# Encoder layer: dilated attention, bidirectional gated linear attention, gated feed-forward network

A Trainium2 kernel in Tile, and a series of changes to it. Each change is traced through the code, then its result is given.

`pa_phase` walks 16 steps `(s, g)`; in each, every 128-row tile gets 24 matmuls (float32r high and low parts) into a `pj` tile, and even steps evacuate for dilated attention, odd ones for gated linear attention. Four calls of `tick()` per tile run delayed work that `later(n, fn)` queued, and attention advances as a generator between projection matmuls. `gates` computes the log gates and their cumulative sums in three such stages `a`, `b` and `c`, and stores the sums to `bcs`. `of_phase` then applies the output projection, partly interleaved with the tail of `pa_phase`, and the feed-forward network. PE runs in code order under `tc.manual_schedule`; the other engines are reordered, and all are ordered by data dependences and by tile slots, each given at a tile's first write and held until its last access.

## The inputs

The reference program's inputs, by name, type and shape:

~~~text
x_prompt: float32 [1, 512, 1024]
x_sample: float32 [1, 1024, 1024]
g_mix: float32 [1, 1024]
w_in: float32 [1, 1024, 3104]
w_gate_f: float32 [1, 16, 256]
b_gate_f: float32 [1, 256]
w_gate_b: float32 [1, 16, 256]
b_gate_b: float32 [1, 256]
g_gla: float32 [1, 128]
w_out: float32 [1, 1024, 1024]
g_ffn: float32 [1, 1024]
w_ffn_gate: float32 [1, 1024, 2816]
w_ffn_up: float32 [1, 1024, 2816]
w_ffn_down: float32 [1, 2816, 1024]
g_final: float32 [1024]
~~~

## The kernel

This version passes the check below.

~~~python
from contextlib import ExitStack
from collections import deque
import numpy as np
import concourse.bass as bass
from concourse import mybir
from concourse.masks import make_identity
F32 = mybir.dt.float32
R32 = mybir.dt.float32r
I32 = mybir.dt.int32
AF = mybir.ActivationFunctionType
ALU = mybir.AluOpType
D = 1024
EPS = 1e-6
SEQS = [(0, 1024), (1024, 512)]
PSUM = bass.MemoryType.PSUM
def f32(ap):
    return ap.bitcast(F32)
def pa_phase(tc, x, w_in, g_mix, w_z, b_z, g_gla, c_bias, c_rope, c_tri, c_msk, catT, bcs, ident):
    nc = tc.nc
    st = ExitStack()
    E = st.enter_context
    sr = ExitStack()
    ER = sr.enter_context
    cst = E(tc.tile_pool(name="pa_c", bufs=1))
    hp = ER(tc.tile_pool(name="pa_h", bufs=8, side="right"))
    wp = ER(tc.tile_pool(name="pa_w", bufs=11, side="right"))
    rp = E(tc.tile_pool(name="pa_raw", bufs=3))
    dp = ER(tc.tile_pool(name="pa_d", bufs=1, side="right"))
    gp = E(tc.tile_pool(name="pa_g", bufs=1))
    tp = E(tc.tile_pool(name="pa_t", bufs=2))
    sp = E(tc.tile_pool(name="pa_s", bufs=3))
    pp = E(tc.tile_pool(name="pa_p", bufs=2))
    sm = E(tc.tile_pool(name="pa_sm", bufs=4))
    pj = E(tc.tile_pool(name="ps_pj", bufs=2, space=PSUM))
    psc = E(tc.tile_pool(name="ps_sc", bufs=2, space=PSUM))
    ptr = E(tc.tile_pool(name="ps_tr", bufs=2, space=PSUM))
    pv_ = E(tc.tile_pool(name="ps_pv", bufs=1, space=PSUM))
    pgl = E(tc.tile_pool(name="ps_gl", bufs=1, space=PSUM))
    V, A, G, PE = nc.vector, nc.scalar, nc.gpsimd, nc.tensor
    mh = cst.tile([128, 1], F32, name="mh")
    one = cst.tile([128, 1], F32, name="one")
    gm = cst.tile([128, 8], F32, name="gm")
    gg = cst.tile([128, 1], F32, name="gg")
    bias = cst.tile([128, 1920], F32, name="bias")
    rope = cst.tile([128, 8, 32], F32, name="rope")
    msk = cst.tile([128, 128], I32, name="msk")
    tri = cst.tile([128, 258], R32, name="tri")
    bz = cst.tile([128, 512], F32, name="bz")
    wz = cst.tile([128, 512], R32, name="wz")
    rstd = cst.tile([128, 12], F32, name="rstd")
    rstd8 = cst.tile([128, 12], F32, name="rstd8")
    V.memset(mh, -0.5)
    V.memset(one, 1.0)
    A.preload_act_table_set("natural_log_exp_and_others")
    def load_consts():
        nc.sync.dma_start(gg, g_gla)
        nc.sync.dma_start(rope, c_rope)
        nc.sync.dma_start(msk, c_msk)
        r = rp.tile([128, 512], F32, tag="raw", name="triraw")
        nc.sync.dma_start(r[:, :258], c_tri)
        A.copy(tri, r[:, :258])
        nc.sync.dma_start(bz, b_z.partition_broadcast(128))
        r = rp.tile([128, 512], F32, tag="raw", name="wzraw")
        V.memset(r, 0.0)
        for i in range(4):
            for d in range(2):
                dst = r[32 * i + 16 * d:32 * i + 16 * d + 16].rearrange("p (h d c) -> p h d c", d=2, c=64)
                nc.sync.dma_start(dst[:, :, d], w_z[d].rearrange("p (h c) -> p h c", c=64))
        A.copy(wz, r)
        V.tensor_tensor(wz[64:128], r[64:128], f32(wz)[64:128], op=ALU.subtract)
        nc.sync.dma_start(bias, c_bias)
    now = [0]
    tasks = {}
    def later(n, fn):
        tasks.setdefault(now[0] + n, []).append(fn)
    hh, hl, xin = {}, {}, {}
    def x_load(s, t):
        T = SEQS[s][0] // 128 + t
        xr = sp.tile([128, D], F32, tag="sc", name="xr")
        nc.sync.dma_start(xr, x[T * 128:(T + 1) * 128, :])
        xin[s, t] = xr
    def x_prep(s, t):
        T = SEQS[s][0] // 128 + t
        xr = xin.pop((s, t))
        h = hp.tile([128, 8, 128], R32, tag="hh", name="hh")
        l = hp.tile([128, 8, 128], R32, tag="hl", name="hl")
        hh[s, t], hl[s, t] = h, l
        for j in range(2):
            p = psc.tile([128, 4, 128], F32, tag="sc", name="pxt")
            for k in range(4):
                PE.transpose(p[:, k, :], xr[:, (4 * j + k) * 128:(4 * j + k + 1) * 128], ident)
            js = slice(4 * j, 4 * j + 4)
            A.copy(h[:, js], p)
            V.tensor_tensor(l[:, js], p, f32(h[:, js]), op=ALU.subtract)
        ss = sm.tile([128, 1], F32, tag="ss", name="ss")
        A.activation(xr, xr, AF.Square, accum_out=ss)
        ms = sm.tile([128, 1], F32, tag="ms", name="ms")
        G.tensor_scalar(ms, ss, 1.0 / D, EPS, op0=ALU.mult, op1=ALU.add)
        G.tensor_tensor(rstd[:, T:T + 1], ms, mh, op=ALU.pow)
        G.tensor_scalar(rstd8[:, T:T + 1], rstd[:, T:T + 1], 0.125, 1.0, op0=ALU.mult, op1=ALU.mult)
    W = {}
    def load_w(s, g, k, r=None):
        n = 416 if g == 0 else 384
        if r is None:
            r = rp.tile([128, 512], F32, tag="raw", name="wraw")
        nc.sync.dma_start(r[:, :n], w_in[g][:, k, :])
        h = wp.tile([128, 416], R32, tag="wh", name="wh")
        l = wp.tile([128, 416], R32, tag="wl", name="wl")
        A.activation(h[:, :n], r[:, :n], AF.Copy, scale=gm[:, k:k + 1])
        V.scalar_tensor_tensor(l[:, :n], r[:, :n], gm[:, k:k + 1], f32(h)[:, :n], op0=ALU.mult, op1=ALU.subtract)
        W[s, g, k] = (h, l)
    hs = {}
    def gates(s, t, ps):
        t0, S = SEQS[s]
        T = t0 // 128 + t
        g = tp.tile([128, 128], F32, tag="g32", bufs=1, name="g32")
        A.activation(g.rearrange("p (a b) -> p a b", a=4), ps[:, None, 384:416].to_broadcast([128, 4, 32]),
                     AF.Copy, scale=rstd[:, T:T + 1])
        bz_, bl_ = (pp, "pth"), (pp, "ptl")
        if s == 0 and t == 2:
            bz_, bl_ = (gp, "gqT"), (gp, "gat")
        if s == 0 and t == 3:
            bz_, bl_ = (gp, "gv"), (gp, "gr")
        def a():
            p = ptr.tile([128, 512], F32, tag="tr", name="ptr")
            PE.transpose(p[:, :128], g, ident)
            gs = tp.tile([128, 128], R32, tag="gs", bufs=1, name="gs")
            A.copy(gs, p[:, :128])
            for r in (32, 96):
                V.tensor_tensor(gs[r:r + 32], p[r:r + 32, :128], f32(gs)[r:r + 32], op=ALU.subtract)
            later(2, lambda: b(gs))
        def b(gs):
            zt = bz_[0].tile([128, 2, 512], F32, tag=bz_[1], name="zt")
            z, m = zt[:, 0], zt[:, 1]
            at = bl_[0].tile([128, 2, 512], R32, tag=bl_[1], name="lat")
            ah, al = at[:, 0], at[:, 1]
            p = ptr.tile([128, 512], F32, tag="tr", name="ptr")
            PE.matmul(p, lhsT=gs, rhs=wz, start=True, stop=True)
            V.tensor_tensor(z, p, bz, op=ALU.add)
            V.tensor_scalar(m, z, 0.0, None, op0=ALU.min)
            V.scalar_tensor_tensor(z, m, 2.0, z, op0=ALU.mult, op1=ALU.subtract)
            A.activation(z, z, AF.Exp)
            A.activation(z, z, AF.Ln, bias=one)
            G.tensor_tensor(z, m, z, op=ALU.subtract)
            A.copy(ah, z)
            G.tensor_tensor(al, z, f32(ah), op=ALU.subtract)
            later(9 if s == 0 and t < 4 else 6, lambda: c(m, ah, al))
        def c(m, ah, al):
            p = ptr.tile([128, 512], F32, tag="tr", name="ptr")
            for d in range(2):
                v4 = lambda q: q.rearrange("p (h d c) -> p h d c", d=2, c=64)[:, :, d]
                PE.matmul(v4(p), lhsT=tri[:, 128 * d:128 * d + 128], rhs=v4(ah), start=True, stop=False)
                PE.matmul(v4(p), lhsT=tri[:, 128 * d:128 * d + 128], rhs=v4(al), start=False, stop=True)
            A.copy(m, p)
            nc.sync.dma_start(bcs[t0 + t * 128:t0 + t * 128 + 128, :], m)
            p = ptr.tile([128, 512], F32, tag="tr", name="ptr")
            for h in range(4):
                for i, q in enumerate((ah, al)):
                    PE.matmul(p[:, 2 * h:2 * h + 2], lhsT=q[:, 128 * h:128 * h + 128], rhs=tri[:, 256:258],
                              start=(i == 0), stop=(i == 1))
            V.tensor_copy(hs[s][:, :, t, :], p[:, :8].rearrange("p (h c) -> p h c", c=2))
            if t == 0:
                rho[s] = gp.tile([128, 4, 8], F32, tag="rho", name="rho")
            else:
                r = rho[s][:, :, t - 1]
                V.tensor_tensor(r, hs[s][:, :, t - 1, 1], hs[s][:, :, t, 0], op=ALU.add)
                A.activation(r, r, AF.Exp)
        later(1, a)
    rho = {}
    dil = {}
    def d_new(s, g):
        qk = dp.tile([128, 4, 1024], R32, tag="qk", name="qk")
        kl = dp.tile([128, 2, 1024], R32, tag="kl", name="kl")
        v = dp.tile([128, 8, 2, 128], R32, tag="v", name="v")
        dil[s, g] = (qk, kl, v)
    def d_evac(s, g, t, ps):
        T = SEQS[s][0] // 128 + t
        qk, kl, v = dil[s, g]
        a = tp.tile([128, 4, 2, 64], F32, tag="qk32", name="qk32")
        A.activation(a, ps[:, :256].rearrange("p (a d) -> p a d", d=64)[:, :, None, :].to_broadcast([128, 4, 2, 64]),
                     AF.Copy, scale=rstd[:, T:T + 1])
        a = a.rearrange("p a b d -> p (a b) d")
        pv3 = ps[:, 256:384].rearrange("p (h d) -> p h d", d=64)
        A.activation(v[:, t, :, 0:64], pv3, AF.Copy, scale=rstd[:, T:T + 1])
        V.scalar_tensor_tensor(v[:, t, :, 64:128], pv3, rstd[:, T:T + 1], f32(v[:, t, :, 0:64]),
                               op0=ALU.mult, op1=ALU.subtract)
        x16 = a[:, :, 0:16]
        u = tp.tile([128, 8, 16], F32, tag="ru", bufs=1, name="ru")
        w = tp.tile([128, 8, 16], F32, tag="rw", bufs=1, name="rw")
        cs = rope[:, t, :]
        R = G if s == 0 and g == 0 else V
        R.tensor_tensor(u, x16, cs[:, None, 0:16].to_broadcast([128, 8, 16]), op=ALU.mult)
        R.tensor_tensor(w[:, :, 0:8], a[:, :, 8:16], cs[:, None, 16:24].to_broadcast([128, 8, 8]), op=ALU.mult)
        R.tensor_tensor(w[:, :, 8:16], a[:, :, 0:8], cs[:, None, 24:32].to_broadcast([128, 8, 8]), op=ALU.mult)
        R.tensor_tensor(x16, u, w, op=ALU.add)
        def tr():
            p = ptr.tile([128, 4, 128], F32, tag="tr", name="ptr")
            for i in range(4):
                PE.transpose(p[:, i, :], a[:, 2 * i:2 * i + 2, :].rearrange("p a b -> p (a b)"), ident)
            sl = slice(t * 128, t * 128 + 128)
            A.copy(qk[:, :, sl], p)
            V.tensor_tensor(kl[:, :, sl], p[:, 2:4], f32(qk[:, 2:4, sl]), op=ALU.subtract)
            V.tensor_tensor(qk[64:128, 0:2, sl], p[64:128, 0:2], f32(qk[64:128, 0:2, sl]), op=ALU.subtract)
        later(4, tr)
    def attend(s, g):
        t0, S = SEQS[s]
        n = S // 128
        qk, kl, v = dil[s, g]
        units = [(h, t) for h in range(2) for t in range(n)]
        N = len(units)
        scs, pt = {}, {}
        def sc_(j):
            h, t = units[j]
            qs = qk[:, h, t * 128:t * 128 + 128]
            sc = sp.tile([128, 1024], F32, tag="sc", name="sc")
            mx = sm.tile([128, 2], F32, tag="mx", name="mx")
            for c in range(S // 512):
                p = psc.tile([128, 512], F32, tag="sc", name="psc")
                cs = slice(512 * c, 512 * c + 512)
                PE.matmul(p, lhsT=qs, rhs=qk[:, 2 + h, cs], start=True, stop=False)
                PE.matmul(p, lhsT=qs, rhs=kl[:, h, cs], start=False, stop=True)
                o = 896 - 128 * t + 512 * c
                V.tensor_tensor_reduce(sc[:, cs], p, bias[:, o:o + 512], scale=1.0, scalar=-3e38,
                                       op0=ALU.add, op1=ALU.max, accum_out=mx[:, c:c + 1])
            nm = sm.tile([128, 1], F32, tag="nm", name="nm")
            if S > 512:
                V.tensor_scalar(nm, mx[:, 0:1], mx[:, 1:2], -0.125, op0=ALU.max, op1=ALU.mult)
            else:
                V.tensor_scalar(nm, mx[:, 0:1], -0.125, None, op0=ALU.mult)
            l = sm.tile([128, 1], F32, tag="l", name="l")
            A.activation(sc[:, :S], sc[:, :S], AF.Exp, bias=nm, scale=0.125, accum_out=l)
            rl = sm.tile([128, 1], F32, tag="rl", name="rl")
            V.reciprocal(rl, l)
            G.tensor_scalar(sc[:, :S], sc[:, :S], rl, 1.0, op0=ALU.mult, op1=ALU.mult)
            scs[j] = sc
        def tr_(j):
            sc = scs.pop(j)
            i = j % 2
            if i == 0:
                for jj in range(n // 4):
                    pt[j // 2, jj] = (pp.tile([128, 4, 256], R32, tag="pth", name="pth"),
                                      pp.tile([128, 4, 256], R32, tag="ptl", name="ptl"))
            for jj in range(n // 4):
                p = ptr.tile([128, 4, 128], F32, tag="tr", name="ptr")
                for k in range(4):
                    PE.transpose(p[:, k, :], sc[:, (4 * jj + k) * 128:(4 * jj + k) * 128 + 128], ident)
                a, b = pt[j // 2, jj]
                a = a[:, :, i * 128:i * 128 + 128]
                A.copy(a, p)
                V.tensor_tensor(b[:, :, i * 128:i * 128 + 128], p, f32(a), op=ALU.subtract)
        def pv(m):
            h, t = units[2 * m]
            head = 2 * (g // 2) + h
            p = pv_.tile([128, 256], F32, tag="pv", name="pv")
            for k in range(n):
                a, b = pt[m, k // 4]
                PE.matmul(p, lhsT=v[:, k, h, :], rhs=a[:, k % 4, :], start=(k == 0), stop=False)
                PE.matmul(p, lhsT=v[:, k, h, :], rhs=b[:, k % 4, :], start=False, stop=(k == n - 1))
            o = tp.tile([64, 256], F32, tag="oT", name="oT")
            A.copy(o, p[64:128])
            V.tensor_tensor(o, p[0:64], o, op=ALU.add)
            nc.sync.dma_start(catT[64 * head:64 * head + 64, t0 + 128 * t:t0 + 128 * t + 256], o)
        for j in range(N + 3):
            if j < N:
                sc_(j)
            if j >= 4 and j % 2 == 0:
                pv((j - 4) // 2)
            if 2 <= j < N + 2:
                tr_(j - 2)
            yield
    gl = {}
    def g_new(s, g):
        d = {}
        for nm in ("qT", "at", "v", "r", "S"):
            d[nm] = gp.tile([128, 8, 128], F32, tag="g" + nm, name="g" + nm)
        gl[s, g] = d
    e_t = {}
    def g_gate(s, g, t):
        t0 = SEQS[s][0]
        hd = g // 2
        e = tp.tile([128, 3, 2, 64], F32, tag="e", name="e")
        nc.sync.dma_start(e[:, 2], bcs[t0 + t * 128:t0 + t * 128 + 128, hd * 128:hd * 128 + 128]
                          .rearrange("t (d c) -> t d c", d=2))
        A.activation(e[:, 0], e[:, 2], AF.Exp)
        A.activation(e[:, 1], e[:, 2], AF.Exp, scale=-1.0)
        e_t[s, g, t] = e
    def g_evac(s, g, t, ps):
        t0, S = SEQS[s]
        T = t0 // 128 + t
        n = S // 128
        hd = g // 2
        d = gl[s, g]
        e = e_t.pop((s, g, t))
        qi = tp.tile([128, 2, 64], F32, tag="qi", name="qi")
        ki = tp.tile([128, 2, 64], F32, tag="ki", name="ki")
        V.scalar_tensor_tensor(qi, ps[:, None, 0:64].to_broadcast([128, 2, 64]), rstd8[:, T:T + 1], e[:, 0],
                               op0=ALU.mult, op1=ALU.mult)
        V.scalar_tensor_tensor(ki, ps[:, None, 64:128].to_broadcast([128, 2, 64]), rstd[:, T:T + 1], e[:, 1],
                               op0=ALU.mult, op1=ALU.mult)
        A.activation(d["v"][:, t], ps[:, 128:256], AF.Copy, scale=rstd[:, T:T + 1])
        A.activation(d["r"][:, t], ps[:, 256:384], AF.Copy, scale=rstd[:, T:T + 1])
        kT = tp.tile([128, 128], F32, tag="kT", name="kT")
        qT = d["qT"][:, t]
        def tr():
            p = ptr.tile([128, 512], F32, tag="tr", name="ptr")
            PE.transpose(p[:, 0:128], qi.rearrange("p a b -> p (a b)"), ident)
            PE.transpose(p[:, 128:256], ki.rearrange("p a b -> p (a b)"), ident)
            A.copy(qT, p[:, 0:128])
            V.tensor_copy(kT, p[:, 128:256])
            later(2, att)
        def att():
            p = pgl.tile([128, 512], F32, tag="gl", name="pgl")
            pb = ptr.tile([128, 512], F32, tag="tr", name="ptr")
            PE.matmul(p[:, 128:256], lhsT=ki.rearrange("p a b -> p (a b)"), rhs=d["v"][:, t], start=True, stop=True)
            PE.matmul(p[:, 0:128], lhsT=kT[0:64], rhs=qT[0:64], start=True, stop=True)
            PE.matmul(pb[:, 0:128], lhsT=kT[64:128], rhs=qT[64:128], start=True, stop=True)
            at = d["at"][:, t]
            Sx = d["S"]
            u = gp.tile([128, 8, 128], F32, tag="gu", name="gu") if t == 0 else d["u"]
            d["u"] = u
            r = rho[s]
            A.copy(u[64:128, t], p[64:128, 128:256])
            if t == 0:
                A.copy(u[0:64, 0], p[0:64, 128:256])
            else:
                V.scalar_tensor_tensor(u[0:64, t], u[0:64, t - 1], r[0:64, hd, t - 1:t], p[0:64, 128:256],
                                       op0=ALU.mult, op1=ALU.add)
                G.tensor_scalar(Sx[0:64, t], u[0:64, t - 1], r[0:64, hd, t - 1:t], 1.0, op0=ALU.mult, op1=ALU.mult)
            A.copy(at, p[:, 0:128])
            V.copy_predicated(at, msk, pb[:, 0:128])
        later(4, tr)
    def g_scan(s, g):
        n = SEQS[s][1] // 128
        hd = g // 2
        d = gl[s, g]
        u, Sx = d["u"], d["S"]
        r = rho[s]
        for t in range(n - 2, -1, -1):
            G.tensor_scalar(Sx[64:128, t], u[64:128, t + 1], r[64:128, hd, t:t + 1], 1.0, op0=ALU.mult, op1=ALU.mult)
            if t > 0:
                G.tensor_tensor(u[64:128, t], u[64:128, t], Sx[64:128, t], op=ALU.add)
    def g_silu(s, g, c):
        rr = gl[s, g]["r"][:, 4 * c:4 * c + 4].rearrange("p a b -> p (a b)")
        zt = pp.tile([128, 2, 512], F32, tag="pth", name="zt")
        z, m = zt[:, 0], zt[:, 1]
        V.tensor_scalar(m, rr, 0.0, None, op0=ALU.min)
        V.scalar_tensor_tensor(z, m, 2.0, rr, op0=ALU.mult, op1=ALU.subtract)
        A.activation(z, z, AF.Exp)
        A.activation(z, z, AF.Ln, bias=one)
        V.tensor_tensor(z, m, z, op=ALU.subtract)
        A.activation(z, z, AF.Exp)
        G.tensor_tensor(rr, rr, z, op=ALU.mult)
    def g_out(s, g, t):
        t0, S = SEQS[s]
        n = S // 128
        hd = g // 2
        d = gl[s, g]
        p = psc.tile([128, 512], F32, tag="sc", name="pgo")
        PE.matmul(p[:, 0:128], lhsT=d["at"][:, t], rhs=d["v"][:, t], start=True, stop=False)
        r0 = 64 if t == 0 else 0
        r1 = 64 if t == n - 1 else 128
        PE.matmul(p[:, 0:128], lhsT=d["qT"][r0:r1, t], rhs=d["S"][r0:r1, t], start=False, stop=True)
        sq = tp.tile([128, 128], F32, tag="gsq", bufs=4, name="gsq")
        ss = sm.tile([128, 1], F32, tag="ss", name="ss")
        A.activation(sq, p[:, 0:128], AF.Square, accum_out=ss)
        ms = sm.tile([128, 1], F32, tag="ms", name="ms")
        rs = sm.tile([128, 1], F32, tag="rs", name="rs")
        G.tensor_scalar(ms, ss, 1.0 / 128, EPS, op0=ALU.mult, op1=ALU.add)
        G.tensor_tensor(rs, ms, mh, op=ALU.pow)
        V.scalar_tensor_tensor(sq, p[:, 0:128], rs, d["r"][:, t], op0=ALU.mult, op1=ALU.mult)
        def tr():
            p = ptr.tile([128, 512], F32, tag="tr", name="ptr")
            PE.transpose(p[:, 0:128], sq, ident)
            o = tp.tile([128, 128], F32, tag="goT", name="goT")
            A.activation(o, p[:, 0:128], AF.Copy, scale=gg)
            nc.sync.dma_start(catT[512 + 128 * hd:512 + 128 * hd + 128, t0 + 128 * t:t0 + 128 * t + 128], o)
        later(3, tr)
    att = [None, 0.0, 0.0]
    def att_steps():
        if att[0] is None:
            return
        att[2] += att[1]
        while att[2] >= 1.0 and att[0] is not None:
            att[2] -= 1.0
            if next(att[0], "end") == "end":
                att[0] = None
    def att_drain():
        while att[0] is not None:
            if next(att[0], "end") == "end":
                att[0] = None
    def tick():
        for fn in tasks.pop(now[0], ()):
            fn()
        att_steps()
        now[0] += 1
    steps = [(s, g) for s in range(2) for g in range(8)]
    x_load(0, 0)
    nc.sync.dma_start(gm, g_mix)
    x_prep(0, 0)
    big = [pp.tile([128, 2, 512], F32, tag="pth", name="wraw2") for _ in range(2)]
    raws = [None, None, big[0][:, 0], big[0][:, 1], big[1][:, 0], big[1][:, 1], None, None]
    for k in range(8):
        load_w(0, 0, k, raws[k])
        if k == 2:
            x_load(0, 1)
    x_prep(0, 1)
    x_load(0, 2)
    load_consts()
    for si, (s, g) in enumerate(steps):
        t0, S = SEQS[s]
        n = S // 128
        cols = 416 if g == 0 else 384
        nxt = steps[si + 1] if si + 1 < len(steps) else None
        if g == 0:
            hs[s] = gp.tile([128, 4, 8, 2], F32, tag="hs", name="hs")
        if g % 2 == 0:
            d_new(s, g)
        else:
            g_new(s, g)
            g_gate(s, g, 0)
            N = 2 * n + 3
            q = 4 * n
            def start(s=s, g=g, N=N, q=q):
                att[0], att[1], att[2] = attend(s, g - 1), N / (q - 7.0), 0.0
            later(6, start)
        if g % 2 == 0 and si > 0:
            ps_, pg = steps[si - 1]
            m = SEQS[ps_][1] // 128
            later(7, lambda ps_=ps_, pg=pg: g_scan(ps_, pg))
            for c in range(m // 4 - 1, -1, -1):
                later(4, lambda ps_=ps_, pg=pg, c=c: g_silu(ps_, pg, c))
            sp_ = 3 if n == 8 and m == 8 else 2 if m == 4 else 1
            for i in range(m):
                later((10 if m == 8 else 9) + sp_ * i, lambda ps_=ps_, pg=pg, t=m - 1 - i: g_out(ps_, pg, t))
        def mm(ps, t, k):
            wh, wl = W[s, g, k]
            a, b = hh[s, t], hl[s, t]
            for i, (l_, r_) in enumerate(((a, wh), (a, wl), (b, wh))):
                PE.matmul(ps[:, :cols], lhsT=l_[:, k, :], rhs=r_[:, :cols],
                          start=(k == 0 and i == 0), stop=(k == 7 and i == 2))
        first = {}
        if si == 0:
            for t in range(2):
                first[t] = pj.tile([128, 512], F32, tag="pj", name="pj")
            for k in range(8):
                for t in range(2):
                    mm(first[t], t, k)
        for t in range(n):
            ps = first[t] if t in first else pj.tile([128, 512], F32, tag="pj", name="pj")
            if s == 0 and g == 0:
                if t + 3 < n:
                    x_load(0, t + 3)
            for qd in range(4):
                if t not in first:
                    for k in (2 * qd, 2 * qd + 1):
                        mm(ps, t, k)
                if s == 0 and g == 0 and qd == 1 and t + 2 < n:
                    x_prep(0, t + 2)
                if qd == 3:
                    if g % 2 == 0:
                        if t == 0:
                            att_drain()
                        if g == 0:
                            gates(s, t, ps)
                        d_evac(s, g, t, ps)
                    else:
                        g_evac(s, g, t, ps)
                        if t + 1 < n:
                            g_gate(s, g, t + 1)
                tick()
                if nxt:
                    j = 4 * (t - (n - 2)) + qd
                    if t == n - 2 and qd >= 1:
                        load_w(*nxt, qd - 1)
                    elif t == n - 1 and qd >= 1:
                        load_w(*nxt, qd + 2)
            if s == 0 and g == 7:
                if 3 <= t < 7:
                    x_load(1, t - 3)
                if t >= 4:
                    x_prep(1, t - 4)
        if nxt:
            for k in (6, 7):
                load_w(*nxt, k)
    att_drain()
    sr.close()
    yield pj
    s, g = steps[-1]
    while tasks:
        tick()
        yield
    g_scan(s, g)
    g_silu(s, g, 0)
    yield
    yield
    for t in range(3, -1, -1):
        g_out(s, g, t)
        tick()
        yield
        tick()
        yield
    while tasks:
        tick()
        yield
    st.close()
NF = 22
NT = 12
def of_phase(tc, x, catT, w_out, g_ffn, wg, wu, wd, g_fin, y, ident, before):
    nc = tc.nc
    V, A, G, PE = nc.vector, nc.scalar, nc.gpsimd, nc.tensor
    pj = next(before)
    sx = ExitStack()
    so = ExitStack()
    xr_p = sx.enter_context(tc.tile_pool(name="of_xr", bufs=1, side="right", reuse_waits="tile"))
    ct = so.enter_context(tc.tile_pool(name="of_ct", bufs=2, side="right", reuse_waits="tile"))
    wo = so.enter_context(tc.tile_pool(name="of_wo", bufs=1, side="right", reuse_waits="tile"))
    sw = ExitStack()
    wr = sw.enter_context(tc.tile_pool(name="of_wr", bufs=5, side="right", reuse_waits="tile"))
    x2 = [xr_p.tile([128, D], F32, name=f"x2_{i}") for i in range(2)]
    woh, cat = {}, {}
    def load_wo(k):
        raw = wr.tile([128, D], F32, tag="wraw", name="wraw")
        nc.sync.dma_start(raw, w_out[k])
        h = wo.tile([128, D], R32, name=f"woh{k}")
        l = wo.tile([128, D], R32, name=f"wol{k}")
        A.copy(h, raw)
        V.tensor_tensor(l, raw, f32(h), op=ALU.subtract)
        woh[k] = (h, l)
    def load_cat(t):
        raw = ct.tile([128, 8, 128], F32, tag="craw", bufs=1, name="craw")
        nc.sync.dma_start(raw, catT.rearrange("(k p) t -> p k t", p=128)[:, :, t * 128:(t + 1) * 128])
        h = ct.tile([128, 8, 128], R32, tag="ch", name="ch")
        l = ct.tile([128, 8, 128], R32, tag="cl", name="cl")
        A.copy(h, raw)
        V.tensor_tensor(l, raw, f32(h), op=ALU.subtract)
        cat[t] = (h, l)
    def o_mm(t, ps, k0, k1):
        h, l = cat[t]
        for k in range(k0, k1):
            wh, wl = woh[k]
            for i, (a, b) in enumerate(((h, wh), (h, wl), (l, wh))):
                for j in range(2):
                    PE.matmul(ps[j], lhsT=a[:, k, :], rhs=b[:, j * 512:(j + 1) * 512],
                              start=(k == 0 and i == 0), stop=(k == 7 and i == 2))
        if k1 == 8:
            for j in range(2):
                xs = x2[t][:, j * 512:(j + 1) * 512]
                V.tensor_tensor(xs, ps[j], xs, op=ALU.add)
    load_wo(0)
    load_cat(0)
    for k in range(1, 8):
        load_wo(k)
    sw.close()
    load_cat(1)
    for t in range(2):
        nc.sync.dma_start(x2[t], x[t * 128:(t + 1) * 128, :])
    work = [(t, k) for t in range(2) for k in range(8)]
    ps = None
    nb = 0
    for _ in before:
        nb += 1
        if nb > 3 and work:
            t, k = work.pop(0)
            if k == 0:
                ps = [pj.tile([128, 512], F32, tag="pj", name="pso") for _ in range(2)]
            o_mm(t, ps, k, k + 1)
    st = ExitStack()
    E = st.enter_context
    og = E(tc.tile_pool(name="of_g", bufs=2, reuse_waits="tile"))
    small = E(tc.tile_pool(name="of_small", bufs=4, reuse_waits="tile"))
    hpl = E(tc.tile_pool(name="of_h", bufs=1, reuse_waits="tile"))
    psA = E(tc.tile_pool(name="psA", bufs=4, space=PSUM, reuse_waits="tile"))
    psB = E(tc.tile_pool(name="psB", bufs=4, space=PSUM, reuse_waits="tile"))
    mh = small.tile([128, 1], F32, name="mh2", bufs=1)
    V.memset(mh, -0.5)
    x2 += [hpl.tile([128, D], F32, name=f"x2_{i}") for i in range(2, NT)]
    hh = [hpl.tile([128, 8, 512], R32, name=f"hh{i}") for i in range(2)]
    hl = [hpl.tile([128, 8, 512], R32, name=f"hl{i}") for i in range(2)]
    gB = og.tile([128, D], F32, tag="g", bufs=1, name="gB")
    for t in range(2, 4):
        nc.sync.dma_start(x2[t], x[t * 128:(t + 1) * 128, :])
    nc.sync.dma_start(gB, g_ffn.partition_broadcast(128))
    def rms(t, gain, out):
        ss = small.tile([128, 1], F32, tag="ss", name="ss")
        A.activation(out, x2[t], AF.Square, accum_out=ss)
        ms = small.tile([128, 1], F32, tag="ms", name="ms")
        G.tensor_scalar(ms, ss, 1.0 / D, EPS, op0=ALU.mult, op1=ALU.add)
        r = small.tile([128, 1], F32, tag="rs", name="rs")
        G.tensor_tensor(r, ms, mh, op=ALU.pow)
        V.scalar_tensor_tensor(out, x2[t], r, gain, op0=ALU.mult, op1=ALU.mult)
    h2 = {}
    def o_norm(t):
        h2[t] = og.tile([128, D], F32, tag="h2", bufs=3, name="h2")
        rms(t, gB, h2[t])
    def o_tr(t, j):
        s = h2[t]
        b, o = divmod(t, 4)
        ps = psB.tile([128, 4, 128], F32, tag="b", name="pst")
        for k in range(4):
            PE.transpose(ps[:, k, :], s[:, (4 * j + k) * 128:(4 * j + k + 1) * 128], ident)
        dh = hh[b][:, 4 * j:4 * j + 4, o * 128:(o + 1) * 128]
        dl = hl[b][:, 4 * j:4 * j + 4, o * 128:(o + 1) * 128]
        A.copy(dh, ps)
        V.tensor_tensor(dl, ps, f32(dh), op=ALU.subtract)
    for t, k in work:
        if k == 0:
            ps = [pj.tile([128, 512], F32, tag="pj", name="pso") for _ in range(2)]
        o_mm(t, ps, k, k + 1)
    for t in range(2):
        o_norm(t)
    for t in range(2, NT):
        if t == 2:
            load_cat(2)
        if t + 1 < NT:
            load_cat(t + 1)
        if t + 2 < NT:
            nc.sync.dma_start(x2[t + 2], x[(t + 2) * 128:(t + 3) * 128, :])
        ps = [psA.tile([128, 512], F32, tag="a", name="pso") for _ in range(2)]
        o_mm(t, ps, 0, 8)
        if t < 8:
            o_norm(t)
        if t - 2 < 8:
            o_tr(t - 2, 0)
            o_tr(t - 2, 1)
    so.close()
    sf = ExitStack()
    wp = sf.enter_context(tc.tile_pool(name="fw", bufs=3, side="right", reuse_waits="tile"))
    dp = sf.enter_context(tc.tile_pool(name="fd", bufs=3, side="right", reuse_waits="tile"))
    ap_ = sf.enter_context(tc.tile_pool(name="fa", bufs=2, side="right", reuse_waits="tile"))
    h3 = sf.enter_context(tc.tile_pool(name="of_h3", bufs=1, side="right", reuse_waits="tile"))
    hh.append(h3.tile([128, 8, 512], R32, name="hh2"))
    hl.append(h3.tile([128, 8, 512], R32, name="hl2"))
    W = {}
    def load_gu(f, which):
        raw = wp.tile([128, 8, 128], F32, tag="raw", name="raw")
        nc.sync.dma_start(raw, (wg if which == 0 else wu)[f])
        h = wp.tile([128, 8, 128], R32, tag="gh", name="gh")
        l = wp.tile([128, 8, 128], R32, tag="gl", name="gl")
        A.copy(h, raw)
        G.tensor_tensor(l, raw, f32(h), op=ALU.subtract)
        W[f, which] = (h, l)
    def load_d(f):
        raw = wp.tile([128, D], F32, tag="raw", name="raw")
        nc.sync.dma_start(raw, wd[f])
        r = []
        for j in range(2):
            h = dp.tile([128, 512], R32, tag="dh", name="dh")
            l = dp.tile([128, 512], R32, tag="dl", name="dl")
            rr = raw[:, j * 512:(j + 1) * 512]
            A.copy(h, rr)
            G.tensor_tensor(l, rr, f32(h), op=ALU.subtract)
            r.append((h, l))
        W[f, 2] = r
    act = {}
    def gu(f, tb, extra=()):
        pss = []
        ex = list(extra)
        for w in range(2):
            ps = psA.tile([128, 512], F32, tag="a", name="psg")
            wh, wl = W[f, w]
            for k in range(8):
                for i, (a, b) in enumerate(((wh, hh), (wh, hl), (wl, hh))):
                    PE.matmul(ps, lhsT=a[:, k, :], rhs=b[tb][:, k, :], start=(k == 0 and i == 0),
                              stop=(k == 7 and i == 2))
                if k in (3, 7) and ex:
                    ex.pop(0)()
            pss.append(ps)
        s = ap_.tile([128, 512], F32, tag="s", name="s")
        A.activation(s, pss[0], AF.Silu)
        V.tensor_tensor(s, pss[1], s, op=ALU.mult)
        h = ap_.tile([128, 512], R32, tag="ah", name="ah")
        l = ap_.tile([128, 512], R32, tag="al", name="al")
        A.copy(h, s)
        V.tensor_tensor(l, s, f32(h), op=ALU.subtract)
        act[f, tb] = (h, l)
    def dn(f, tb):
        h, l = act.pop((f, tb))
        for o in range(4):
            for j in range(2):
                dh, dl = W[f, 2][j]
                ps = psB.tile([128, 512], F32, tag="b", name="psd")
                sl = slice(o * 128, (o + 1) * 128)
                PE.matmul(ps, lhsT=h[:, sl], rhs=dh, start=True, stop=False)
                PE.matmul(ps, lhsT=h[:, sl], rhs=dl, start=False, stop=False)
                PE.matmul(ps, lhsT=l[:, sl], rhs=dh, start=False, stop=True)
                xs = x2[tb * 4 + o][:, j * 512:(j + 1) * 512]
                V.tensor_tensor(xs, ps, xs, op=ALU.add)
            if f == NF - 1:
                t = tb * 4 + o
                out = og.tile([128, D], F32, tag="h2", bufs=3, name="yo")
                rms(t, gF, out)
                nc.sync.dma_start(y[t * 128:(t + 1) * 128, :], out)
    load_gu(0, 0)
    load_gu(0, 1)
    prev = None
    for f in range(NF):
        for tb in range(3):
            if f == 0 and tb < 2:
                ts = range(8 + 2 * tb, 10 + 2 * tb)
                for t in ts:
                    o_norm(t)
                gu(f, tb, [lambda t=t, j=j: o_tr(t, j) for t in ts for j in range(2)])
            elif f == 0 and tb == 2:
                gu(f, tb)
                gF = og.tile([128, D], F32, tag="g", bufs=1, name="gF")
                nc.sync.dma_start(gF, g_fin.partition_broadcast(128))
            else:
                gu(f, tb)
            if tb == 0:
                load_d(f)
            if prev:
                dn(*prev)
            prev = (f, tb)
            if f + 1 < NF and tb >= 1:
                load_gu(f + 1, tb - 1)
    dn(*prev)
    sf.close()
    st.close()
    sx.close()
def consts():
    f=np.float32
    d=np.arange(1920)[None,:]-896-np.arange(128)[:,None]
    ad=abs(d)
    m=(ad<=64).astype(int)+((d%4==0)&(ad<=256))+((d%16==0)&(ad<=1024))
    bias=np.where(m>0,8*np.log(np.maximum(m,1)),-1e30).astype(f)
    inv=(np.float64(500000.0)**(-np.arange(0,16,2)/16.0)).astype(f)
    ang=np.arange(1024,dtype=f)[:,None]*inv[None,:]
    c=np.cos(ang.astype(np.float64)); s=np.sin(ang.astype(np.float64))
    rope=np.concatenate([c,c,-s,s],1).astype(f).reshape(8,128,32).transpose(1,0,2)
    i=np.arange(128)
    tf=((i[:,None]<=i[None,:]).astype(f)-(i[:,None]<=63).astype(f))/16
    tb=((i[:,None]>=i[None,:]).astype(f)-(i[:,None]>=64).astype(f))/16
    hi=np.stack([(i<64),(i>=64)],1).astype(f)/16
    tri=np.concatenate([tf,tb,hi],1).astype(f)
    msk=(i[:,None]>i[None,:]).astype(np.int32)
    return bias,np.ascontiguousarray(rope),tri,msk
def layout_win(w):
    w=w.reshape(8,128,3104).transpose(1,0,2)
    q,k,v=w[...,0:512],w[...,512:1024],w[...,1024:1536]
    qa,ka=w[...,1536:1792],w[...,1792:2048]
    va,ra,gl=w[...,2048:2560],w[...,2560:3072],w[...,3072:3104]
    out=[]
    for i in range(4):
        a=slice(128*i,128*i+128); b=slice(64*i,64*i+64)
        p=[q[...,a],k[...,a],v[...,a]]
        if i==0: p.append(gl)
        out.append(np.ascontiguousarray(np.concatenate(p,-1)))
        out.append(np.ascontiguousarray(np.concatenate([qa[...,b],ka[...,b],va[...,a],ra[...,a]],-1)))
    return out
def encoder_layer(tc, a, y):
    with tc.tile_pool(name="ident", bufs=1) as c:
        ident = c.tile([128, 128], F32, name="ident")
        make_identity(tc.nc, ident)
        catT = tc.dram_tile([1024, 1536], F32, name="catT")
        bcs = tc.dram_tile([1536, 512], F32, name="bcs")
        with tc.manual_schedule(engines={mybir.EngineType.PE}):
            pa = pa_phase(tc, a["x"], [a[f"w_in{i}"] for i in range(8)], a["g_mix"], a["w_z"], a["b_z"],
                          a["g_gla"], a["c_bias"], a["c_rope"], a["c_tri"], a["c_msk"], catT, bcs, ident)
            of_phase(tc, a["x"], catT, a["w_out"], a["g_ffn"], a["w_gate"], a["w_up"], a["w_down"],
                     a["g_final"], y, ident, pa)
def layout(i):
    x = np.concatenate([i["x_sample"][0], i["x_prompt"][0]], 0)
    bias, rope, tri, msk = consts()
    a = {
        "x": x,
        "g_mix": i["g_mix"][0].reshape(8, 128).T,
        "w_z": np.stack([i["w_gate_f"][0], i["w_gate_b"][0]]),
        "b_z": np.stack([i["b_gate_f"][0].reshape(4, 64), i["b_gate_b"][0].reshape(4, 64)], 1).reshape(512),
        "g_gla": i["g_gla"][0].reshape(128, 1),
        "w_out": i["w_out"][0].reshape(8, 128, 1024),
        "g_ffn": i["g_ffn"][0],
        "w_gate": i["w_ffn_gate"][0].reshape(8, 128, 22, 128).transpose(2, 1, 0, 3),
        "w_up": i["w_ffn_up"][0].reshape(8, 128, 22, 128).transpose(2, 1, 0, 3),
        "w_down": i["w_ffn_down"][0].reshape(22, 128, 1024),
        "g_final": i["g_final"],
        "c_bias": bias, "c_rope": rope, "c_tri": tri, "c_msk": msk,
    }
    for j, w in enumerate(layout_win(i["w_in"][0])):
        a[f"w_in{j}"] = w
    return {k: np.ascontiguousarray(v) for k, v in a.items()}
def kernel(**inputs):
    import concourse.bacc as _bacc
    import concourse.tile as _tile
    from concourse.bass_utils import run_bass_kernel_spmd as _run
    arrays = layout({k: np.asarray(v) for k, v in inputs.items()})
    nc = _bacc.Bacc("TRN2", target_bir_lowering=False, num_devices=1, dynamic_dma_scratch_size=1024)
    args = {
        k: nc.dram_tensor(f"in_{k}", v.shape, mybir.dt.from_np(v.dtype), kind="ExternalInput").ap()
        for k, v in arrays.items()
    }
    y = nc.dram_tensor("out_y", (1536, 1024), F32, kind="ExternalOutput").ap()
    with _tile.TileContext(nc) as tc:
        encoder_layer(tc, args, y)
    r = _run(nc, [{f"in_{k}": v for k, v in arrays.items()}], core_ids=[0])
    out = r.results[0]["out_y"]
    return out[1024:].reshape(1, 512, 1024), out[:1024].reshape(1, 1024, 1024)
~~~

## The check

Each version is built for the chip and then run in the instruction-level simulator with its race detector on. The run must end, and the outputs must be finite and agree with the reference within bounds. A version can fail by a data race (a PSUM bank conflict among them), a semaphore race, a deadlock, NaN or inf, wrong values, a read of memory that it has not written, or a refusal by the build. The simulator fills memory that was never written with NaN and refuses most reads of bytes that still belong to an earlier tile. Tile gives a tile its slot at its first write; tiles of one tag take their slots in the order in which the code first writes them, while other ready work may be reordered; a deadlock over slots is found when the kernel is built.

## Change 1, to the kernel above

~~~diff
--- before.py
+++ after.py
@@ -117,9 +117,9 @@
         A.activation(g.rearrange("p (a b) -> p a b", a=4), ps[:, None, 384:416].to_broadcast([128, 4, 32]),
                      AF.Copy, scale=rstd[:, T:T + 1])
         bz_, bl_ = (pp, "pth"), (pp, "ptl")
-        if s == 0 and t == 2:
+        if s == 0 and t % 4 == 2:
             bz_, bl_ = (gp, "gqT"), (gp, "gat")
-        if s == 0 and t == 3:
+        if s == 0 and t % 4 == 3:
             bz_, bl_ = (gp, "gv"), (gp, "gr")
         def a():
             p = ptr.tile([128, 512], F32, tag="tr", name="ptr")
@@ -144,7 +144,7 @@
             G.tensor_tensor(z, m, z, op=ALU.subtract)
             A.copy(ah, z)
             G.tensor_tensor(al, z, f32(ah), op=ALU.subtract)
-            later(9 if s == 0 and t < 4 else 6, lambda: c(m, ah, al))
+            later(9 if s == 0 else 6, lambda: c(m, ah, al))
         def c(m, ah, al):
             p = ptr.tile([128, 512], F32, tag="tr", name="ptr")
             for d in range(2):
@@ -514,12 +514,10 @@
     xr_p = sx.enter_context(tc.tile_pool(name="of_xr", bufs=1, side="right", reuse_waits="tile"))
     ct = so.enter_context(tc.tile_pool(name="of_ct", bufs=2, side="right", reuse_waits="tile"))
     wo = so.enter_context(tc.tile_pool(name="of_wo", bufs=1, side="right", reuse_waits="tile"))
-    sw = ExitStack()
-    wr = sw.enter_context(tc.tile_pool(name="of_wr", bufs=5, side="right", reuse_waits="tile"))
     x2 = [xr_p.tile([128, D], F32, name=f"x2_{i}") for i in range(2)]
     woh, cat = {}, {}
     def load_wo(k):
-        raw = wr.tile([128, D], F32, tag="wraw", name="wraw")
+        raw = ct.tile([128, D], F32, tag="wraw", bufs=1, name="wraw")
         nc.sync.dma_start(raw, w_out[k])
         h = wo.tile([128, D], R32, name=f"woh{k}")
         l = wo.tile([128, D], R32, name=f"wol{k}")
@@ -546,20 +544,20 @@
             for j in range(2):
                 xs = x2[t][:, j * 512:(j + 1) * 512]
                 V.tensor_tensor(xs, ps[j], xs, op=ALU.add)
+    load_cat(0)
     load_wo(0)
-    load_cat(0)
-    for k in range(1, 8):
-        load_wo(k)
-    sw.close()
-    load_cat(1)
+    load_wo(1)
     for t in range(2):
         nc.sync.dma_start(x2[t], x[t * 128:(t + 1) * 128, :])
+    for k in range(2, 8):
+        load_wo(k)
+    load_cat(1)
     work = [(t, k) for t in range(2) for k in range(8)]
     ps = None
     nb = 0
     for _ in before:
         nb += 1
-        if nb > 3 and work:
+        if nb > 2 and work:
             t, k = work.pop(0)
             if k == 0:
                 ps = [pj.tile([128, 512], F32, tag="pj", name="pso") for _ in range(2)]
~~~

The change puts the `gates` temporaries of tiles 6 and 7 in `gp` tags, delays every `s == 0` `c` by nine ticks, loads `w_out` through one `wraw` slot in `ct`, and reorders loads and `o_mm`. Two things are to be checked: whether `c` frees `gv` and `gr` before PE needs what `g_evac(0, 1, ...)` writes there, and whether the single `wraw` slot feeds `o_mm` without a circular wait.

For tile 7, `b` runs at tick 34 and writes `zt` in tag `gv` and `lat` in tag `gr`, one slot each. Its `c` follows nine ticks later, at tick 43. `g_evac(0, 1, 0)` is traced after that `b` and before tick 35, so its `A.activation(d["v"][:, t], ...)` is the next first write of `gv` and waits until `c` has finished with `m`.

Step (0, 1) starts at tick 32, so tile 2's matmuls begin ahead of tick 40. `pj` has two slots, and tiles 0 and 1 hold both, because both evacuations write the `gv` tile that has no slot. PE keeps code order: it stands at tile 2's first `mm` for `pj`; `pj` waits for `g_evac`; `g_evac` waits for `gv`; `gv` waits for `c`, whose matmuls lie behind all 24 of tile 2's. The circle is closed.

Each `wraw` tile is read only by `A.copy` and a V subtraction into its own `woh` and `wol`, so that slot waits for no PE work behind it. The deadlock stands at `gv` and `pj`.

Verdict: it deadlocks.

Result: the version deadlocked.

~~~text
DeadlockException: Deadlock detected!
Tile gv_1014 (needed by I-1068, InstActivation from kernel.py::300) is waiting for a slot of tag 'gv' (without tag= or offset=, a tile's tag is its name) of pool 'pa_g' (bufs=1); all of that tag's slots are held by zt_1046.
Tile wh_2154 (needed by I-2156, InstActivation from kernel.py::109) is waiting for a slot of tag 'wh' (without tag= or offset=, a tile's tag is its name) of pool 'pa_w' (bufs=11); all of that tag's slots are held by wh_1002, wh_1008, wh_2001, wh_2013, wh_2072, wh_821, wh_845, wh_896, wh_921, wh_945, wh_996.
Tile wraw_2215 (needed by I-2216, InstDMACopy from kernel.py::106) is waiting for a slot of tag 'raw' of pool 'pa_raw' (bufs=3); all of that tag's slots are held by wraw_2152, wraw_2185, wraw_2209.
[cut]
~~~

## Change 2, to the kernel above

~~~diff
--- before.py
+++ after.py
@@ -144,7 +144,7 @@
             G.tensor_tensor(z, m, z, op=ALU.subtract)
             A.copy(ah, z)
             G.tensor_tensor(al, z, f32(ah), op=ALU.subtract)
-            later(9 if s == 0 and t < 4 else 6, lambda: c(m, ah, al))
+            later(9 if s == 0 else 6, lambda: c(m, ah, al))
         def c(m, ah, al):
             p = ptr.tile([128, 512], F32, tag="tr", name="ptr")
             for d in range(2):
@@ -514,12 +514,10 @@
     xr_p = sx.enter_context(tc.tile_pool(name="of_xr", bufs=1, side="right", reuse_waits="tile"))
     ct = so.enter_context(tc.tile_pool(name="of_ct", bufs=2, side="right", reuse_waits="tile"))
     wo = so.enter_context(tc.tile_pool(name="of_wo", bufs=1, side="right", reuse_waits="tile"))
-    sw = ExitStack()
-    wr = sw.enter_context(tc.tile_pool(name="of_wr", bufs=5, side="right", reuse_waits="tile"))
     x2 = [xr_p.tile([128, D], F32, name=f"x2_{i}") for i in range(2)]
     woh, cat = {}, {}
     def load_wo(k):
-        raw = wr.tile([128, D], F32, tag="wraw", name="wraw")
+        raw = ct.tile([128, D], F32, tag="wraw", bufs=1, name="wraw")
         nc.sync.dma_start(raw, w_out[k])
         h = wo.tile([128, D], R32, name=f"woh{k}")
         l = wo.tile([128, D], R32, name=f"wol{k}")
@@ -546,20 +544,20 @@
             for j in range(2):
                 xs = x2[t][:, j * 512:(j + 1) * 512]
                 V.tensor_tensor(xs, ps[j], xs, op=ALU.add)
+    load_cat(0)
     load_wo(0)
-    load_cat(0)
-    for k in range(1, 8):
-        load_wo(k)
-    sw.close()
-    load_cat(1)
+    load_wo(1)
     for t in range(2):
         nc.sync.dma_start(x2[t], x[t * 128:(t + 1) * 128, :])
+    for k in range(2, 8):
+        load_wo(k)
+    load_cat(1)
     work = [(t, k) for t in range(2) for k in range(8)]
     ps = None
     nb = 0
     for _ in before:
         nb += 1
-        if nb > 3 and work:
+        if nb > 2 and work:
             t, k = work.pop(0)
             if k == 0:
                 ps = [pj.tile([128, 512], F32, tag="pj", name="pso") for _ in range(2)]
~~~

The change delays every `s == 0` `c` by nine ticks, replaces the `of_wr` pool by one `wraw` slot in `ct`, and reorders the loads and the start of `o_mm`. Two things are to be checked: whether `c` of tile 7 can run on PE although `tr_` has already asked for `pth`, `ptl` and `ptr` slots, and whether the later left-side pools fit beside `of_ct` with `wraw`.

`c` of tiles 4 to 7 now runs at ticks 31, 35, 39 and 43. `b` of tile 7, at tick 34, waits for tile 5's `pth` slot, which `c` frees at tick 35; its `p` holds one of two `ptr` slots meanwhile. Attention starts at tick 38 with 19/25 of a step per tick, so `tr_(0)` falls in tick 41 and asks for two `pth` and `ptl` pairs. Tile 6's pair is free after tick 39, so the first `ptr` tile drains; the second keeps its slot until tile 7's pair is free. Tick 42 has no task and no attention step. At tick 43 `c` is listed first: its two `p` tiles use the one free `ptr` slot in turn, drained by `A.copy(m, p)` and the copy to `hs`, which need no new slot. PE therefore passes.

On the right lie `of_xr` 8 KiB, `of_ct` 24 with `wraw`, and `of_wo` 64. On the left, `ident`, `of_g`, `of_small` and `of_h` take 121. The sum, 217 KiB per partition, is below the 222 that `pa_phase` already occupies.

Verdict: it passes the check.

Result: the version passed the check.

## Change 3, to the kernel above

This one passes the check and is taken as given; a later change starts from it.

~~~diff
--- before.py
+++ after.py
@@ -154,19 +154,27 @@
             A.copy(m, p)
             nc.sync.dma_start(bcs[t0 + t * 128:t0 + t * 128 + 128, :], m)
             p = ptr.tile([128, 512], F32, tag="tr", name="ptr")
-            for h in range(4):
-                for i, q in enumerate((ah, al)):
-                    PE.matmul(p[:, 2 * h:2 * h + 2], lhsT=q[:, 128 * h:128 * h + 128], rhs=tri[:, 256:258],
-                              start=(i == 0), stop=(i == 1))
-            V.tensor_copy(hs[s][:, :, t, :], p[:, :8].rearrange("p (h c) -> p h c", c=2))
-            if t == 0:
-                rho[s] = gp.tile([128, 4, 8], F32, tag="rho", name="rho")
-            else:
-                r = rho[s][:, :, t - 1]
-                V.tensor_tensor(r, hs[s][:, :, t - 1, 1], hs[s][:, :, t, 0], op=ALU.add)
-                A.activation(r, r, AF.Exp)
+            for i, q in enumerate((ah, al)):
+                PE.matmul(p[0:2], lhsT=tri[:, 256:258], rhs=q, start=(i == 0), stop=(i == 1))
+            hr = rp.tile([128, 512], F32, tag="raw", name="hr")[0:2]
+            V.tensor_copy(hr, p[0:2])
+            nc.sync.dma_start(hs[s][2 * t:2 * t + 2], hr)
+            if t == S // 128 - 1:
+                later(4, lambda: rhos(s))
         later(1, a)
     rho = {}
+    def rhos(s):
+        n = SEQS[s][1] // 128
+        r = gp.tile([128, 4, 16], F32, tag="rho", name="rho")
+        p = ptr.tile([128, 512], F32, tag="tr", name="ptr")
+        for h in range(4):
+            PE.transpose(p[:, 16 * h:16 * h + 2 * n], hs[s][0:2 * n, 128 * h:128 * h + 128], ident[0:2 * n, 0:2 * n])
+        p3 = p[:, 0:64].rearrange("p (h c) -> p h c", h=4)
+        V.tensor_copy(r[:, :, :2 * n], p3[:, :, :2 * n])
+        r4 = r.rearrange("p h (t c) -> p h t c", c=2)
+        V.tensor_tensor(r4[:, :, :n - 1, 0], r4[:, :, :n - 1, 1], r4[:, :, 1:n, 0], op=ALU.add)
+        A.activation(r4[:, :, :n - 1, 0], r4[:, :, :n - 1, 0], AF.Exp)
+        rho[s] = r4[:, :, :, 0]
     dil = {}
     def d_new(s, g):
         qk = dp.tile([128, 4, 1024], R32, tag="qk", name="qk")
@@ -185,14 +193,13 @@
         V.scalar_tensor_tensor(v[:, t, :, 64:128], pv3, rstd[:, T:T + 1], f32(v[:, t, :, 0:64]),
                                op0=ALU.mult, op1=ALU.subtract)
         x16 = a[:, :, 0:16]
-        u = tp.tile([128, 8, 16], F32, tag="ru", bufs=1, name="ru")
         w = tp.tile([128, 8, 16], F32, tag="rw", bufs=1, name="rw")
         cs = rope[:, t, :]
         R = G if s == 0 and g == 0 else V
-        R.tensor_tensor(u, x16, cs[:, None, 0:16].to_broadcast([128, 8, 16]), op=ALU.mult)
         R.tensor_tensor(w[:, :, 0:8], a[:, :, 8:16], cs[:, None, 16:24].to_broadcast([128, 8, 8]), op=ALU.mult)
         R.tensor_tensor(w[:, :, 8:16], a[:, :, 0:8], cs[:, None, 24:32].to_broadcast([128, 8, 8]), op=ALU.mult)
-        R.tensor_tensor(x16, u, w, op=ALU.add)
+        R.tensor_tensor(x16, x16, cs[:, None, 0:16].to_broadcast([128, 8, 16]), op=ALU.mult)
+        R.tensor_tensor(x16, x16, w, op=ALU.add)
         def tr():
             p = ptr.tile([128, 4, 128], F32, tag="tr", name="ptr")
             for i in range(4):
@@ -278,11 +285,11 @@
     def g_gate(s, g, t):
         t0 = SEQS[s][0]
         hd = g // 2
-        e = tp.tile([128, 3, 2, 64], F32, tag="e", name="e")
-        nc.sync.dma_start(e[:, 2], bcs[t0 + t * 128:t0 + t * 128 + 128, hd * 128:hd * 128 + 128]
+        e = tp.tile([128, 2, 2, 64], F32, tag="e", name="e")
+        nc.sync.dma_start(e[:, 1], bcs[t0 + t * 128:t0 + t * 128 + 128, hd * 128:hd * 128 + 128]
                           .rearrange("t (d c) -> t d c", d=2))
-        A.activation(e[:, 0], e[:, 2], AF.Exp)
-        A.activation(e[:, 1], e[:, 2], AF.Exp, scale=-1.0)
+        A.activation(e[:, 0], e[:, 1], AF.Exp)
+        A.activation(e[:, 1], e[:, 1], AF.Exp, scale=-1.0)
         e_t[s, g, t] = e
     def g_evac(s, g, t, ps):
         t0, S = SEQS[s]
@@ -318,7 +325,7 @@
             Sx = d["S"]
             u = gp.tile([128, 8, 128], F32, tag="gu", name="gu") if t == 0 else d["u"]
             d["u"] = u
-            r = rho[s]
+            r = rho.get(s)
             A.copy(u[64:128, t], p[64:128, 128:256])
             if t == 0:
                 A.copy(u[0:64, 0], p[0:64, 128:256])
@@ -360,7 +367,7 @@
         r0 = 64 if t == 0 else 0
         r1 = 64 if t == n - 1 else 128
         PE.matmul(p[:, 0:128], lhsT=d["qT"][r0:r1, t], rhs=d["S"][r0:r1, t], start=False, stop=True)
-        sq = tp.tile([128, 128], F32, tag="gsq", bufs=4, name="gsq")
+        sq = tp.tile([128, 128], F32, tag="gsq", bufs=3, name="gsq")
         ss = sm.tile([128, 1], F32, tag="ss", name="ss")
         A.activation(sq, p[:, 0:128], AF.Square, accum_out=ss)
         ms = sm.tile([128, 1], F32, tag="ms", name="ms")
@@ -401,9 +408,7 @@
     raws = [None, None, big[0][:, 0], big[0][:, 1], big[1][:, 0], big[1][:, 1], None, None]
     for k in range(8):
         load_w(0, 0, k, raws[k])
-        if k == 2:
-            x_load(0, 1)
-    x_prep(0, 1)
+    x_load(0, 1)
     x_load(0, 2)
     load_consts()
     for si, (s, g) in enumerate(steps):
@@ -412,7 +417,7 @@
         cols = 416 if g == 0 else 384
         nxt = steps[si + 1] if si + 1 < len(steps) else None
         if g == 0:
-            hs[s] = gp.tile([128, 4, 8, 2], F32, tag="hs", name="hs")
+            hs[s] = gp.tile([16, 512], F32, tag="hs", name="hs")
         if g % 2 == 0:
             d_new(s, g)
         else:
@@ -438,24 +443,16 @@
             for i, (l_, r_) in enumerate(((a, wh), (a, wl), (b, wh))):
                 PE.matmul(ps[:, :cols], lhsT=l_[:, k, :], rhs=r_[:, :cols],
                           start=(k == 0 and i == 0), stop=(k == 7 and i == 2))
-        first = {}
-        if si == 0:
-            for t in range(2):
-                first[t] = pj.tile([128, 512], F32, tag="pj", name="pj")
-            for k in range(8):
-                for t in range(2):
-                    mm(first[t], t, k)
         for t in range(n):
-            ps = first[t] if t in first else pj.tile([128, 512], F32, tag="pj", name="pj")
+            ps = pj.tile([128, 512], F32, tag="pj", name="pj")
             if s == 0 and g == 0:
                 if t + 3 < n:
                     x_load(0, t + 3)
             for qd in range(4):
-                if t not in first:
-                    for k in (2 * qd, 2 * qd + 1):
-                        mm(ps, t, k)
-                if s == 0 and g == 0 and qd == 1 and t + 2 < n:
-                    x_prep(0, t + 2)
+                for k in (2 * qd, 2 * qd + 1):
+                    mm(ps, t, k)
+                if s == 0 and g == 0 and qd == 3 and t + 1 < n:
+                    x_prep(0, t + 1)
                 if qd == 3:
                     if g % 2 == 0:
                         if t == 0:
~~~

## Change 4, to the kernel above

~~~diff
--- before.py
+++ after.py
@@ -278,11 +278,11 @@
     def g_gate(s, g, t):
         t0 = SEQS[s][0]
         hd = g // 2
-        e = tp.tile([128, 3, 2, 64], F32, tag="e", name="e")
-        nc.sync.dma_start(e[:, 2], bcs[t0 + t * 128:t0 + t * 128 + 128, hd * 128:hd * 128 + 128]
+        e = tp.tile([128, 2, 2, 64], F32, tag="e", name="e")
+        nc.sync.dma_start(e[:, 1], bcs[t0 + t * 128:t0 + t * 128 + 128, hd * 128:hd * 128 + 128]
                           .rearrange("t (d c) -> t d c", d=2))
-        A.activation(e[:, 0], e[:, 2], AF.Exp)
-        A.activation(e[:, 1], e[:, 2], AF.Exp, scale=-1.0)
+        A.activation(e[:, 0], e[:, 1], AF.Exp)
+        A.activation(e[:, 1], e[:, 1], AF.Exp, scale=-1.0)
         e_t[s, g, t] = e
     def g_evac(s, g, t, ps):
         t0, S = SEQS[s]
~~~

The change shrinks `e` in `g_gate` from three planes to two, loading the `bcs` block into `e[:, 1]` and overwriting it with its negated exponential. Two things are to be checked: whether the activation into `e[:, 0]` has read the loaded block before `e[:, 1]` is overwritten, and whether `g_evac` finds the positive and negative exponentials in the planes that it reads.

The DMA fills `e[:, 1]`, a [128, 2, 64] block with the shape of the rearranged `bcs` rows. `A.activation(e[:, 0], e[:, 1], AF.Exp)` reads it, and `A.activation(e[:, 1], e[:, 1], AF.Exp, scale=-1.0)` reads and overwrites it. The second write against the first read is a tracked write-after-read edge on one tile, so the two cannot be exchanged; both sit on ScalarE, whose queue the Trainium skill's page on PSUM calls strict FIFO. Input and output of the second instruction are the same elements in the same order, the form that `A.activation(z, z, AF.Exp)` already uses in `b`. The positive exponential is thus taken from the loaded block.

`g_evac` pops the tile and multiplies `qi` by `e[:, 0]` and `ki` by `e[:, 1]`. Plane 0 holds exp(b) and plane 1 holds exp(-b); nothing reads the raw block or a third plane. The tag keeps two slots, and a later DMA into a slot waits until `qi` and `ki` have read the earlier tile. Each slot shrinks from 1536 to 1024 bytes per partition, so `pa_t` still fits.

Verdict: it passes the check.

Result: the version passed the check.

## Change 5, on top of change 3

~~~diff
--- before.py
+++ after.py
@@ -381,7 +381,7 @@
             o = tp.tile([128, 128], F32, tag="goT", name="goT")
             A.activation(o, p[:, 0:128], AF.Copy, scale=gg)
             nc.sync.dma_start(catT[512 + 128 * hd:512 + 128 * hd + 128, t0 + 128 * t:t0 + 128 * t + 128], o)
-        later(3, tr)
+        later(2, tr)
     att = [None, 0.0, 0.0]
     def att_steps():
         if att[0] is None:
~~~

The change shortens from three ticks to two the delay between `g_out` and the `tr` that transposes `sq` and stores it to `catT`. Two things are to be checked: whether the three `gsq` slots and the PE order admit `tr` at this delay for every `sp_` spacing, and whether `o_mm` work left when `before` ends may still accumulate in its `pj` tiles after `st.close()`.

With `sp_` 1, as step (1, 0) queues it, `g_out` runs at ticks 266 to 273 and `tr` at 268 to 275. At tick 268 the third `g_out` is listed before the first `tr`, so three `sq` tiles are live, one per slot; the fourth is written only after that transpose on PE. With `sp_` 2, and in the last loop, a `tr` falls on the tick of the next `g_out`, so two are live; with `sp_` 3 one is. No `sq` waits for a transpose behind its own successor, so the slots suffice.

The last `tr` now falls at tick 398, so after `yield pj` the generator yields 6 + 2 + 8 + 1 = 17 times. `o_mm` starts at `nb` 4 and does 14 of 16 items, leaving (1, 6) and (1, 7). Their two `pj` tiles were taken at `nb` 12, before `st.close()`. A tile is released only after its last access, and PE reaches `psA` and `psB` tiles only at `t` 2, behind these matmuls; `start` occurs only at `k == 0`. The two sums finish intact.

Verdict: it passes the check.

Result: the version passed the check.

## Change 6, to the kernel above

~~~diff
--- before.py
+++ after.py
@@ -519,7 +519,7 @@
     x2 = [xr_p.tile([128, D], F32, name=f"x2_{i}") for i in range(2)]
     woh, cat = {}, {}
     def load_wo(k):
-        raw = wr.tile([128, D], F32, tag="wraw", name="wraw")
+        raw = ct.tile([128, D], F32, tag="wraw", bufs=1, name="wraw")
         nc.sync.dma_start(raw, w_out[k])
         h = wo.tile([128, D], R32, name=f"woh{k}")
         l = wo.tile([128, D], R32, name=f"wol{k}")
~~~

The change takes the raw tile of `load_wo` from a one-buffer `wraw` tag in `ct` instead of the five-buffer `of_wr` pool, which stays opened and closed without tiles. Two things are to be checked: whether each `wraw` slot is released by its `woh` and `wol` writes without waiting on PE work behind it, and whether `of_g` and `of_h` fit beside `of_ct`, which keeps `wraw` until `so.close()`.

Each `load_wo(k)` fills `raw` by DMA; `A.copy(h, raw)` reads it, and `V.tensor_tensor(l, raw, f32(h), op=ALU.subtract)` reads it last. `h` and `l` are `woh{k}` and `wol{k}`, sixteen tiles with slots of their own that are written once, so neither write waits for an `o_mm`. The memory under them belonged to `hp` and `wp`, whose last PE readers are traced before `sr.close()`. The DMA for `k + 1` therefore waits for one copy and one subtraction and for no PE instruction that follows. The eight loads run one after another, and `o_mm` from `nb` 4 on waits for them.

`of_ct` holds `craw` 4 KiB per partition, `ch` and `cl` 8 each, and `wraw` 4, so 24. With `of_xr` 8 and `of_wo` 64 the right side has 96 KiB; `of_wr` has no tiles and is closed. On the left, `ident`, `of_g` 16, `of_small` and `of_h` 104 make 121. Together that is 217 KiB, while `pa_phase` alone already occupies more than 222, so both pools fit.

Verdict: it passes the check.

Result: the version passed the check.

## Change 7, to the kernel above

~~~diff
--- before.py
+++ after.py
@@ -318,7 +318,7 @@
             Sx = d["S"]
             u = gp.tile([128, 8, 128], F32, tag="gu", name="gu") if t == 0 else d["u"]
             d["u"] = u
-            r = rho[s]
+            r = rho.get(s)
             A.copy(u[64:128, t], p[64:128, 128:256])
             if t == 0:
                 A.copy(u[0:64, 0], p[0:64, 128:256])
@@ -360,7 +360,7 @@
         r0 = 64 if t == 0 else 0
         r1 = 64 if t == n - 1 else 128
         PE.matmul(p[:, 0:128], lhsT=d["qT"][r0:r1, t], rhs=d["S"][r0:r1, t], start=False, stop=True)
-        sq = tp.tile([128, 128], F32, tag="gsq", bufs=4, name="gsq")
+        sq = tp.tile([128, 128], F32, tag="gsq", bufs=3, name="gsq")
         ss = sm.tile([128, 1], F32, tag="ss", name="ss")
         A.activation(sq, p[:, 0:128], AF.Square, accum_out=ss)
         ms = sm.tile([128, 1], F32, tag="ms", name="ms")
@@ -374,7 +374,7 @@
             o = tp.tile([128, 128], F32, tag="goT", name="goT")
             A.activation(o, p[:, 0:128], AF.Copy, scale=gg)
             nc.sync.dma_start(catT[512 + 128 * hd:512 + 128 * hd + 128, t0 + 128 * t:t0 + 128 * t + 128], o)
-        later(3, tr)
+        later(2, tr)
     att = [None, 0.0, 0.0]
     def att_steps():
         if att[0] is None:
~~~

The change reads `rho` with `get` in `att`, cuts `gsq` from four buffers to three, and runs the `tr` of `g_out` two ticks later instead of three. Two things are to be checked: whether three `gsq` slots suffice at this delay where `g_out` runs every tick, and whether `o_mm` work left when `before` ends may still accumulate in its `pj` tiles after `st.close()`.

`rho[s]` is set by `c` of tile 0, at ticks 15 and 268, and `att` first runs at 41 and 281, so `rho.get(s)` returns the same tile. `g_out` runs every tick only as step (1, 0) queues it, ticks 266 to 273, and `tr` follows at 268 to 275. At tick 268 the third `g_out` is listed before the first `tr`: three `sq` tiles, three slots. The fourth `sq` belongs to tick 269, behind that transpose on PE. At spacings of two or three ticks at most two are live, so three slots suffice.

After `yield pj` the generator yields six times for pending tasks, twice after `g_silu`, eight times in the last loop and once for the final `tr`, 17 in all. With `nb > 3`, 14 of 16 items run; (1, 6) and (1, 7) remain. Their `pj` tiles date from `nb` 12, and a tile is released only after its last access. PE meets the first `psA` or `psB` tile at `t` 2, after the remaining matmuls, and `start` is set only at `k == 0`, so no bank is cleared under the sums.

Verdict: it passes the check.

Result: the version passed the check.
